# Two stacks of mixed attention, recurrent, convolution and feed-forward transformer layers

A Trainium2 kernel in Tile, and a series of changes to it. Each change is traced through the code, then its result is given.

The kernel keeps the activations feature-major in eight resident SBUF tiles `h` and runs two layers of a first block, then two layers of a second. Each projection loads weights by DMA, splits weights and inputs into high and low F32R parts on ScalarE and VectorE, and sums three products per chunk into one PSUM bank. The eight PSUM banks are divided among the tags mm, sc, tr, av and bc, and in two parts `bank` sends every second tr tile to bc. In the second block `STEPS2` fixes the order of index projections, top-k rounds, attention and convolution, with the top-k rounds drawn from the generator chain `bg`. Tile orders all reads and writes by their dependencies, and a new tile of a tag waits until a slot of that tag is free.

## The inputs

The reference program's inputs, by name, type and shape:

~~~text
x: float32 [1, 512, 1024]
meta_tokens: float32 [16, 1024]
norm_mix_g: float32 [2, 1024]
w_in: float32 [2, 1024, 2560]
q_norm_g: float32 [2, 64]
k_norm_g: float32 [2, 64]
lambda_q1: float32 [2, 64]
lambda_k1: float32 [2, 64]
lambda_q2: float32 [2, 64]
lambda_k2: float32 [2, 64]
subln_g: float32 [2, 128]
conv_w: float32 [2, 4, 512]
conv_b: float32 [2, 512]
w_rg: float32 [2, 8, 64, 64]
b_rg: float32 [2, 512]
w_ig: float32 [2, 8, 64, 64]
b_ig: float32 [2, 512]
lru_L: float32 [2, 512]
rec_norm_g: float32 [2, 512]
w_out: float32 [2, 1024, 1024]
norm_ffn_g: float32 [2, 1024]
w_gu: float32 [2, 1024, 5632]
w_down: float32 [2, 2816, 1024]
mem_2: float32 [1, 256, 1024]
positions_2: int32 [1, 512]
w_in_2: float32 [2, 1024, 2728]
conv_w_2: float32 [2, 3, 256]
rel_bias_2: float32 [2, 6, 192]
w_mix_out_2: float32 [2, 1024, 1024]
ln1_g_2: float32 [2, 1024]
ln1_b_2: float32 [2, 1024]
w_mq_2: float32 [2, 1024, 1024]
w_mkv_2: float32 [2, 1024, 2048]
w_mo_2: float32 [2, 1024, 1024]
ln2_g_2: float32 [2, 1024]
ln2_b_2: float32 [2, 1024]
w_ff1_2: float32 [2, 1024, 4096]
w_ff2_2: float32 [2, 4096, 1024]
ln3_g_2: float32 [2, 1024]
ln3_b_2: float32 [2, 1024]
~~~

## The kernel

This version passes the check below. Parts that the changes do not touch are left out, as marked.

~~~python
import itertools
import math
from contextlib import ExitStack
import concourse.bass as bass
import concourse.tile as tile
from concourse import mybir
from concourse._compat import with_exitstack
F32 = mybir.dt.float32
F32R = mybir.dt.float32r
BF = mybir.dt.bfloat16
I32 = mybir.dt.int32
AF = mybir.ActivationFunctionType
OP = mybir.AluOpType
AX = mybir.AxisListType
D = 1024
S = 512
NM = 16
T = S + NM
FF1 = 2816
FF2 = 4096
SWAP = [i + 8 if i < 8 else i - 8 if i < 16 else i for i in range(32)]
G_MIX, G_FFN, QG, KG, SUB, CW, CB, BRG, BIG, LRU, RECG, LAM = 0, 8, 16, 17, 18, 19, 35, 39, 43, 47, 51, 55
N_PAR1 = 59
C_ID, C_BLK, C_MASK = 0, 128, 130
C_COS = C_MASK + 240
C_SIN = C_COS + T
C_INV = C_SIN + T
N_CST = C_INV + 4
LN_G, LN_B, CW2 = 0, 24, 48
N_PAR2 = 54
ALPHA = 4.0 ** 0.25
TWO_PI = (6.28125, float.fromhex("0x1.fb4p-10"), 2 * math.pi - 6.28125 - float.fromhex("0x1.fb4p-10"))
SWAP4 = [i + 4 if i < 4 else i - 4 if i < 8 else i for i in range(32)]
RSQRT = (0.7235756368277992, -0.8286977591370136, 0.7162484347877347, -0.6910104446405826)
LOW = -1e30
TAKEN = -3e38
@with_exitstack
def both_blocks(ctx: ExitStack, tc: tile.TileContext, xT, cst, par1, w1in, w1out, w1gu, w1dn, wgate,
                memT, pos, par2, rel, w2in, w2mix, w2mq, w2mkv, w2mo, w2f1, w2f2, out):
    nc = tc.nc
    consts = ctx.enter_context(tc.tile_pool(name="consts", bufs=1))
    wpool = ctx.enter_context(tc.tile_pool(name="w", bufs=1))
    res = ctx.enter_context(tc.tile_pool(name="res", bufs=1))
    psum = ctx.enter_context(tc.tile_pool(name="psum", bufs=1, space=bass.MemoryType.PSUM))
    BANKS = {"mm": 3, "sc": 2, "tr": 1, "av": 1, "bc": 1}
    EXTRA = {"mix1": None, "ff1": None, "mix2": "tr", "cross": "tr", "ff2": None}
    extra, turns = None, {}
    ALL = [(0, 264), (264, 528)]
    REAL = [(16, 528)]
    h = []
    for k in range(8):
        h.append(res.tile([128, T], F32, name=f"h{k}"))
    cs = consts.tile([128, C_COS], F32)
    ct = consts.tile([128, N_CST - C_COS], F32)
    xa = [(res.tile([128, T], F32R, name=f"xh{k}"), res.tile([128, T], F32R, name=f"xl{k}")) for k in range(8)]
    ident = cs[:, C_ID:C_ID + 128]
    blk = cs[:, C_BLK:C_BLK + 2]
    ones = consts.tile([128, 128], F32)
    nc.vector.memset(ones, 1.0 / D)
    one2 = consts.tile([128, 2], F32)
    nc.vector.memset(one2, 1.0)
    ident_b = consts.tile([128, 128], BF)
    mask_b = consts.tile([128, 240], BF)
    cos1, sin1 = ct[:, :T], ct[:, T:2 * T]
    inv = ct[:, 2 * T:]
    def f(ap):
        return ap.bitcast(F32)
    def weight(src, kt=8):
        raw = wpool.tile([128, 8, 128], F32, name="wraw", bufs=3)
        nc.sync.dma_start(raw[:, :kt], src)
        hi = wpool.tile([128, 8, 128], F32R, name="whi", bufs=3)
        nc.scalar.copy(hi[:, :kt], raw[:, :kt])
        lo = wpool.tile([128, 8, 128], F32R, name="wlo", bufs=3)
        nc.vector.tensor_sub(lo[:, :kt], raw[:, :kt], f(hi[:, :kt]))
        return hi, lo
    def mm3(ps, wh, wl, xh, xl, first, last):
        nc.tensor.matmul(ps, wh, xh, start=first, stop=False)
        nc.tensor.matmul(ps, wh, xl, start=False, stop=False)
        nc.tensor.matmul(ps, wl, xh, start=False, stop=last)
    def bank(name):
        n = turns[name] = turns.get(name, 0) + 1
        if name == extra and n % (BANKS[name] + 1) == 0:
            name = "bc"
        return psum.tile([128, 512], F32, name=name, bufs=BANKS[name])
    def share(part):
        nonlocal extra
        extra = EXTRA[part]
    def proj(w, xs, spans):
        got = []
        for a, b in spans:
            ps = bank("mm")
            for k, (xh, xl) in enumerate(xs):
                mm3(ps[:, :b - a], w[0][:, k], w[1][:, k], xh[:, a:b], xl[:, a:b], k == 0, k == len(xs) - 1)
            got.append((ps[:, :b - a], a, b))
        return got
    def split(hi, lo, x):
        nc.scalar.copy(hi, x)
        nc.vector.tensor_sub(lo, x, f(hi))
    def pieces(p, hi, lo, scale):
        nc.scalar.activation(hi, p, AF.Copy, scale=scale)
        nc.vector.scalar_tensor_tensor(lo, p, scale, f(hi), op0=OP.mult, op1=OP.subtract)
    def rsqrt(pool, v, rows, n):
        y = pool.tile([128, 16], F32, name="nwy", bufs=3)
        t = pool.tile([128, 16], F32, name="nwt", bufs=3)
        v, y, t = v[:rows, :n], y[:rows, :n], t[:rows, :n]
        nc.vector.tensor_scalar(y.bitcast(I32), v.bitcast(I32), -0.5, 1597463007.0, op0=OP.mult, op1=OP.add)
        u = pool.tile([128, 16], F32, name="nwu", bufs=3)[:rows, :n]
        nc.vector.tensor_mul(t, y, y)
        nc.vector.tensor_mul(t, t, v)
        nc.vector.tensor_scalar(t, t, -1.0, RSQRT[0], op0=OP.add, op1=OP.mult)
        nc.vector.scalar_tensor_tensor(u, t, RSQRT[1], t, op0=OP.add, op1=OP.mult)
        nc.vector.scalar_tensor_tensor(u, u, RSQRT[2], t, op0=OP.add, op1=OP.mult)
        nc.vector.scalar_tensor_tensor(u, u, RSQRT[3], t, op0=OP.add, op1=OP.mult)
        nc.vector.scalar_tensor_tensor(y, u, 1.0, y, op0=OP.add, op1=OP.mult)
        return y
    def rnorm(pool, xs, a, b, rhs, n, eps):
        c = rhs.shape[1]
        ch = 88 if (b - a) % 88 == 0 else 128
        J = (b - a) // ch
        ps = bank("av")
        for j in range(J):
            for e, x in enumerate(xs):
                nc.tensor.matmul(ps[:ch, 2 * j:2 * j + 2], x[:, a + ch * j:a + ch * j + ch], rhs[:, :2], start=e == 0,
                                 stop=e == len(xs) - 1)
        v = pool.tile([128, 16], F32, name="nwv", bufs=3)
        nc.vector.tensor_scalar(v[:ch, :2 * J], ps[:ch, :2 * J], 1.0 / n, eps, op0=OP.mult, op1=OP.add)
        y = rsqrt(pool, v, ch, 2 * J)
        got = []
        per = J if J * ch <= 512 else J // 2
        if rhs is blk:
            rep = pool.tile([128, 12, 64], F32, name="nrep", bufs=1)
            nc.scalar.copy(rep[:ch, :2 * J], y[:, :, None].to_broadcast([ch, 2 * J, 64]))
        for j0 in range(0, J, per):
            ps = bank("bc")
            for j in range(j0, j0 + per):
                src = rep[:ch, 2 * j:2 * j + 2].rearrange("p a b -> p (a b)") if rhs is blk else \
                    y[:, 2 * j:2 * j + 1].to_broadcast([ch, 128])
                nc.tensor.transpose(ps[:, ch * (j - j0):ch * (j - j0 + 1)], src, ident[:ch, :ch])
            got.append((ps[:, :ch * per], a + ch * j0, a + ch * (j0 + per)))
        return got
    def sumsq(pool, tiles, a, b):
        acc = pool.tile([128, T], F32, name="ss_acc", bufs=1)
        sq = pool.tile([128, T], F32, name="ss_sq", bufs=1)
        for i, t in enumerate(tiles):
            o = sq if i else acc
            nc.gpsimd.tensor_mul(o[:, a:b], t[:, a:b], t[:, a:b])
            if i:
                nc.gpsimd.tensor_add(acc[:, a:b], acc[:, a:b], sq[:, a:b])
        return [acc]
    WOUT = ((0, 1, 2, 3, 4, 5, 6, 7),)
    PAIRS = 3
    TOPK = (1, 2, 3)
    STEPS2 = ('I', 'V', 'i1', 'i2', 'i3', 'Q1', 'Q0', 'K', 'Q2', 'C0', 'd0', 'A00', 'C1', 'A01', 'p', 'A10', 'A11', 'C2', 'v0', 'd2', 'v1', 'p', 'p', 'd3', 'A20', 'd1', 'A21')
    STEPS1 = ("q01", "a0", "q2", "a1", "g01", "q3", "a2", "g2", "a3", "g3")
    QROWS = [(0, 16)] + [(16 + 128 * i, 144 + 128 * i) for i in range(4)]
    KEYS = [128, 256, 384, 512, 528]
    for l in range(2):
        share("mix1")
        lam_init = 0.8 - 0.6 * math.exp(-0.3 * l)
        late = REAL if l == 1 else ALL
        l0 = late[0][0]
        with ExitStack() as lay:
            small = lay.enter_context(tc.tile_pool(name="small", bufs=1))
            par = small.tile([128, N_PAR1], F32)
            nc.sync.dma_start(par, par1[l])
            def col(c):
                return par[:, c:c + 1]
            def prep(gain, a, b):
                for k in range(8):
                    hi, lo = xa[k]
                    nc.scalar.activation(hi[:, a:b], h[k][:, a:b], AF.Copy, scale=col(gain + k))
                    nc.vector.scalar_tensor_tensor(lo[:, a:b], h[k][:, a:b], col(gain + k), f(hi[:, a:b]),
                                                   op0=OP.mult, op1=OP.subtract)
# ... lines 174 to 182 left out
            if l == 0:
                with tc.tile_pool(name="first", bufs=1) as fp:
                    acc = fp.tile([128, T], F32)
                    for k in range(8):
                        sq = fp.tile([128, T], F32, name="sq", bufs=3)
# ... lines 188 to 193 left out
            rbc = small.tile([128, T], F32, name="rbc", bufs=1)
            for p, a, b in rows:
                nc.scalar.copy(rbc[:, a:b], p)
            lt = small.tile([128, 8], F32)
# ... lines 198 to 205 left out
            gs = small.tile([128, 10], F32)
# ... lines 207 to 209 left out
            lc = small.tile([128, 9, 4], F32)
            L = par[:, LRU:LRU + 4]
# ... lines 212 to 226 left out
            with ExitStack() as mixer:
                actb = mixer.enter_context(tc.tile_pool(name="actb", bufs=1))
                at = mixer.enter_context(tc.tile_pool(name="at", bufs=1))
                with ExitStack() as recs:
                    rec = recs.enter_context(tc.tile_pool(name="rec", bufs=1, side="right"))
                    wg = wpool.tile([128, 8, 128], F32, name="wraw", bufs=3)
                    nc.sync.dma_start(wg, wgate[l])
                    wgh = rec.tile([128, 8, 128], F32R)
                    wgl = rec.tile([128, 8, 128], F32R)
# ... lines 236 to 239 left out
                    for i in range(4):
                        w = weight(w1in[l, 12 + i]) if i or w0 is None else w0
                        xr = rec.tile([128, T + 3], F32, name="xr", bufs=1)
# ... lines 243 to 245 left out
                        xc = rec.tile([128, T], F32, name="xc", bufs=1)
# ... lines 247 to 250 left out
                        xch = rec.tile([128, T], F32R, name="xch", bufs=1)
                        xcl = rec.tile([128, T], F32R, name="xcl", bufs=1)
                        split(xch, xcl, xc)
                        rg = rec.tile([128, T], F32, name="rg", bufs=1)
                        ig = rec.tile([128, T], F32, name="ig", bufs=1)
# ... lines 256 to 263 left out
                        d = rec.tile([128, T], F32, name="d", bufs=1)
# ... lines 265 to 273 left out
                        hh = at.tile([128, T], F32, name=f"hh{i}", bufs=1)
# ... lines 275 to 277 left out
                odd = odds.enter_context(tc.tile_pool(name="odd", bufs=1, side="right"))
                heads, mix = {}, [None] * 8
                def qkv(hd):
                    pool = at if hd % 2 == 0 else odd
                    qs = pool.tile([128, 2, T], F32R, name="qs", bufs=1)
                    k1 = pool.tile([128, 2, T], F32R, name="k1", bufs=1)
                    k2 = pool.tile([128, 2, T], F32R, name="k2", bufs=1)
                    for m, gain, spans in ((4 + hd, col(KG), ALL), (hd, gs[:, 0:1], late)):
                        w = weight(w1in[l, m])
                        raw = at.tile([128, T], F32, name="raw", bufs=3)
                        sq = at.tile([128, T], F32, name="sq", bufs=1)
# ... lines 289 to 298 left out
                        hi = at.tile([128, T], F32R, name="nh", bufs=1)
                        lo = at.tile([128, T], F32R, name="nl", bufs=1)
# ... lines 301 to 310 left out
                    raw = at.tile([128, T], F32, name="raw", bufs=3)
                    for p, a, b in proj(w, xa, ALL):
                        nc.vector.tensor_mul(raw[:, a:b], p, rbc[:, a:b])
                    vh = pool.tile([128, 5, 128], F32R, name="vh", bufs=1)
                    vl = pool.tile([128, 5, 128], F32R, name="vl", bufs=1)
# ... lines 316 to 326 left out
                def attend1(hd):
                    qs, k1, k2, vh, vl = heads[hd]
                    oT = at.tile([128, T], F32, name="oT", bufs=1)
                    sq = at.tile([128, T], F32, name="osq", bufs=1)
                    for grp in range(2):
# ... lines 332 to 334 left out
                        ath = at.tile([128, 5, 272], F32R, name="ath", bufs=1)
                        atl = at.tile([128, 5, 272], F32R, name="atl", bufs=1)
# ... lines 337 to 339 left out
                        for i in tiles:
# ... lines 341 to 345 left out
                            st = at.tile([128, 12], F32, name="st", bufs=3)
                            for c in range(2):
                                p = at.tile([128, T], F32, name="p", bufs=3)
# ... lines 349 to 396 left out
                    hi = actb.tile([128, T], F32R, name=f"bh{hd}")
                    lo = actb.tile([128, T], F32R, name=f"bl{hd}")
                    split(hi[:, l0:], lo[:, l0:], oT[:, l0:])
                    mix[hd] = hi, lo
                def gate(hd):
                    w = weight(w1in[l, 16 + hd])
                    gt = at.tile([128, T], F32, name="raw", bufs=3)
                    for p, a, b in proj(w, xa, late):
                        nc.vector.tensor_mul(gt[:, a:b], p, rbc[:, a:b])
                    nc.scalar.activation(gt[:, l0:], gt[:, l0:], AF.Gelu_apprx_tanh)
                    nc.vector.tensor_mul(hs[hd][:, l0:], hs[hd][:, l0:], gt[:, l0:])
                def recout():
                    rows = rnorm(small, sumsq(small, hs, l0, T), l0, T, one2, 512, 1e-6)
                    t2 = [at.tile([128, 2, T], F32R, name=n, bufs=1) for n in ("qs", "k1", "k2")]
                    t1 = [at.tile([128, 5, 128], F32R, name=n, bufs=1).rearrange("p a b -> p (a b)") for n in ("vh", "vl")]
                    spare = [t[:, e] for t in t2 for e in range(2)] + t1
                    for i in range(4):
                        for p, a, b in rows:
                            nc.vector.scalar_tensor_tensor(hs[i][:, a:b], hs[i][:, a:b], col(RECG + i), p, op0=OP.mult, op1=OP.mult)
                        hi, lo = spare[2 * i], spare[2 * i + 1]
                        split(hi[:, l0:T], lo[:, l0:T], hs[i][:, l0:])
                        mix[4 + i] = hi, lo
                def w_out(ks):
                    for m in range(8):
                        w = weight(w1out[l, m])
                        for a, b in late:
                            ps = bank("mm")
                            for k in ks:
                                mm3(ps[:, :b - a], w[0][:, k], w[1][:, k], mix[k][0][:, a:b], mix[k][1][:, a:b], k == ks[0],
                                    k == ks[-1])
                            nc.vector.tensor_add(h[m][:, a:b], h[m][:, a:b], ps[:, :b - a])
# ... lines 428 to 431 left out
                for ks in WOUT:
                    w_out(ks)
                odds.close()
            with ExitStack() as ffn:
                share("ff1")
                ff = ffn.enter_context(tc.tile_pool(name="ff", bufs=1))
                prep(G_FFN, l0, T)
                r2 = small.tile([128, T], F32, name="rbc", bufs=1)
                for p, a, b in rnorm(small, sumsq(small, h, l0, T), l0, T, one2, D, 1e-6):
                    nc.scalar.copy(r2[:, a:b], p)
                f0 = 0
                for nf in (8, 7, 7):
                    ys = []
                    for i in range(nf):
                        wg_ = weight(w1gu[l, 2 * (f0 + i)])
                        sg = ff.tile([128, T], F32, name="sg", bufs=3)
                        for p, a, b in proj(wg_, xa, late):
# ... lines 449 to 451 left out
                        su = ff.tile([128, T], F32, name="su", bufs=3)
# ... lines 453 to 455 left out
                        hi = ff.tile([128, T], F32R, name=f"yh{i}")
                        lo = ff.tile([128, T], F32R, name=f"yl{i}")
                        split(hi[:, l0:], lo[:, l0:], su[:, l0:])
                        ys.append((hi, lo))
                    for m in range(8):
                        w = weight(w1dn[l, m, :, f0:f0 + nf], nf)
                        for p, a, b in proj(w, ys, late):
                            nc.vector.tensor_add(h[m][:, a:b], h[m][:, a:b], p)
                    f0 += nf
    FULL = [(0, S)]
    HALF = [(0, 256), (256, 512)]
    QT = [(128 * i, 128 * i + 128) for i in range(4)]
    x2 = [(hi[:, :S], lo[:, :S]) for hi, lo in xa]
    def X(k, a, b):
        return h[k][:, NM + a:NM + b]
    def phase(nm, w, xs, evac, head=0, tail=0, after=None):
        def one(ms, spans):
            ws = {}
            for sp in spans:
                for m in ms:
                    if m not in ws:
                        ws[m] = weight(w(m))
                    for p, a, b in proj(ws[m], xs, [sp]):
                        evac(m, p, a, b)
                if after and ms and ms[-1] == nm - 1:
                    after(*sp)
        one(list(range(head)), HALF)
        for m in range(head, nm - tail):
            one([m], FULL)
        one(list(range(nm - tail, nm)), HALF)
    with ExitStack() as blk2:
        sm = blk2.enter_context(tc.tile_pool(name="sm", bufs=1))
        tabs = []
        with tc.tile_pool(name="tab", bufs=1) as tb:
            halfpi = tb.tile([128, 1], F32)
            nc.vector.memset(halfpi, math.pi / 2)
            pi = tb.tile([128, S], I32)
            nc.sync.dma_start(pi, bass.AP(tensor=pos.tensor, offset=pos.offset, ap=[[0, 128], [1, S]]))
            pf = tb.tile([128, S], F32)
            nc.vector.tensor_copy(pf, pi)
            for n in range(2):
                ang = tb.tile([128, S], F32, name="ang")
                tn = tb.tile([128, S], F32, name="tn")
                if n:
                    co = sm.tile([128, S], F32, name="co")
                    si = sm.tile([128, S], F32, name="si")
# ... lines 502 to 514 left out
        def parts(pool, name, shape=None, **kw):
            return (pool.tile(shape or [128, S], F32R, name=name + "h", **kw),
                    pool.tile(shape or [128, S], F32R, name=name + "l", **kw))
        def rope(p, a, b, tab, swap):
            co, si = tab
            t = sm.tile([128, S], F32, name="rt", bufs=1)
            u = sm.tile([128, S], F32, name="ru", bufs=1)
            nc.vector.stream_shuffle(t[:, a:b], p, swap)
            nc.vector.tensor_mul(u[:, a:b], p, co[:, a:b])
            nc.gpsimd.tensor_mul(t[:, a:b], t[:, a:b], si[:, a:b])
            nc.vector.tensor_add(u[:, a:b], u[:, a:b], t[:, a:b])
            return u[:, a:b]
        class Norm:
            def __init__(self, pool, g, b, xs, store=False):
                self.pool, self.g, self.b, self.xs, self.store = pool, g, b, xs, store
                self.acc = pool.tile([128, S], F32, name="acc")
            def add(self, m, p, a, b, first=True, last=True):
                if first:
                    nc.vector.scalar_tensor_tensor(X(m, a, b), X(m, a, b), ALPHA, p, op0=OP.mult, op1=OP.add)
                else:
                    nc.vector.tensor_add(X(m, a, b), X(m, a, b), p)
                if last:
                    if m == 0:
                        nc.gpsimd.tensor_copy(self.acc[:, a:b], X(m, a, b))
                    else:
                        nc.gpsimd.tensor_add(self.acc[:, a:b], self.acc[:, a:b], X(m, a, b))
            def finish(self, a, b):
                n = b - a
                mu = bank("bc")[:, :n]
                nc.tensor.matmul(mu, ones, self.acc[:, a:b], start=True, stop=True)
                pairs = []
                for k in range(8):
                    nc.vector.tensor_sub(X(k, a, b), X(k, a, b), mu)
                    sq = self.pool.tile([128, 256], F32, name=f"nsq{k}")
                    nc.scalar.activation(sq, X(k, a, b), AF.Square)
                    if k % 2 and k < 2 * PAIRS:
                        nc.gpsimd.tensor_add(sq, sq, pairs.pop())
                    pairs.append(sq)
                (rs, _, _), = rnorm(sm, pairs, 0, n, one2, D, 1e-5)
                for k in range(8):
                    bias = par[:, self.b + k:self.b + k + 1]
                    nc.vector.scalar_tensor_tensor(X(k, a, b), X(k, a, b), par[:, self.g + k:self.g + k + 1], rs,
                                                   op0=OP.mult, op1=OP.mult)
                    if self.xs:
                        hi, lo = self.xs[k]
                        nc.scalar.activation(hi[:, a:b], X(k, a, b), AF.Identity, bias=bias)
                        nc.vector.scalar_tensor_tensor(lo[:, a:b], X(k, a, b), bias, f(hi[:, a:b]), op0=OP.add, op1=OP.subtract)
                for k in range(8):
                    nc.scalar.activation(X(k, a, b), X(k, a, b), AF.Identity, bias=par[:, self.b + k:self.b + k + 1])
                    if self.store:
                        nc.sync.dma_start(out[k][:, a:b], X(k, a, b))
        for k in range(8):
            split(x2[k][0], x2[k][1], X(k, 0, S))
        for l in range(2):
            par = sm.tile([128, N_PAR2], F32, name="par2", bufs=2)
            nc.sync.dma_start(par, par2[l])
            share("mix2")
            keep = ExitStack()
            mixp = keep.enter_context(tc.tile_pool(name="mixp", bufs=1, side="right"))
            mixb = parts(mixp, "mb", [128, 6, S])
            mix = [None, None] + [(mixb[0][:, k], mixb[1][:, k]) for k in range(6)]
            with ExitStack() as mixer:
                mx = mixer.enter_context(tc.tile_pool(name="mx", bufs=1))
                dq = mx.tile([128, 6, S], F32R, name="dq")
                dk = parts(mx, "dk")
                dvv = parts(mx, "dvv", [128, 4, 128])
                iw = mx.tile([128, 4, 8], F32, name="iw")
                sc = [mx.tile([128, QT[i][1]], F32, name=f"isc{i}") for i in range(4)]
                nc.gpsimd.memset(sc[0][:, :128], 0.0)
                nc.gpsimd.memset(sc[0][:64, 64:128], LOW)
                idxs = ExitStack()
                idx = idxs.enter_context(tc.tile_pool(name="idx", bufs=1, side="right"))
                iq = idx.tile([128, 8, S], F32R, name="iq")
                ik = idx.tile([128, S], F32R, name="ik")
                nat, chk, ch = {}, {}, None
                def win(m):
                    return w2in[l, m]
                def natural():
                    return parts(mx, "n", bufs=1)
                def transposed(raw, n):
                    ps = bank("tr")
                    for j in range(4):
                        nc.tensor.transpose(ps[:, 128 * j:128 * j + n], raw[:n, QT[j][0]:QT[j][1]], ident[:n, :n])
                    return ps.rearrange("p (j c) -> p j c", j=4)
                def attend(ps, nk, bias, dst):
                    st = mx.tile([128, 4], F32, name="st", bufs=4)
                    p = mx.tile([128, S + 2], F32, name="p", bufs=2)
                    nc.vector.tensor_tensor_reduce(p[:, :nk], ps[:, :nk], bias, scale=-1.0, scalar=3.4e38, op0=OP.add,
                                                   op1=OP.min, accum_out=st[:, 0:1])
                    nc.scalar.activation(p[:, :nk], p[:, :nk], AF.Exp, bias=st[:, 0:1], scale=-1.0, accum_out=st[:, 1:2])
                    nc.vector.reciprocal(st[:, 2:3], st[:, 1:2])
                    nc.scalar.activation(p[:, :nk], p[:, :nk], AF.Copy, scale=st[:, 2:3])
                    turn(p, nk, dst)
                def turn(p, nk, dst):
                    ps = bank("tr")
                    for j in range(nk // 128):
                        nc.tensor.transpose(ps[:, 128 * j:128 * j + 128], p[:, 128 * j:128 * j + 128], ident)
                    split(dst[0], dst[1], ps[:, :nk].rearrange("p (j c) -> p j c", c=128))
                def scores(q, k1, k2, n):
                    ps = bank("sc")
                    n = max(n, 256)
                    nc.tensor.matmul(ps[:, :n], q, k1[:, :n], start=True, stop=False)
                    nc.tensor.matmul(ps[:, :n], q, k2[:, :n], start=False, stop=True)
                    return ps
                def index_in(m, p, a, b):
                    u = rope(p, a, b, tabs[1], SWAP4)
                    if a == 0:
                        nat[m] = natural()
                    hi, lo = nat[m][0][:, a:b], nat[m][1][:, a:b]
                    if m < 2:
                        split(hi, lo, u)
                        for e in range(4):
                            for o, t in ((0, hi), (32, lo), (64, hi), (96, lo)):
                                nc.sync.dma_start(f(iq[o:o + 32, 4 * m + e, a:b]), f(t[32 * e:32 * e + 32]))
                    else:
                        nc.scalar.copy(hi, u)
                        nc.scalar.copy(ik[:64, a:b], u[:64])
                        nc.vector.tensor_sub(ik[64:, a:b], u[64:], f(hi[64:]))
                def I():
                    phase(3, win, x2, index_in)
                def V():
                    w = weight(win(3))
                    raw = sm.tile([128, S], F32, name="rt", bufs=1)
                    for p, a, b in proj(w, x2, FULL):
                        nc.scalar.copy(raw[:72], p[:72])
                    p3 = transposed(raw, 72)
                    for o in (0, 64):
                        split(dvv[0][:, :, o:o + 64], dvv[1][:, :, o:o + 64], p3[:, :, :64])
                    nc.vector.tensor_scalar(iw, p3[:, :, 64:72], 8.0 ** -0.5, None, op0=OP.mult)
                def indexer(i):
                    q0, q1 = QT[i]
                    for hd in range(8):
                        ps = bank("sc")
                        nc.tensor.matmul(ps[:, :q1], iq[:, hd, q0:q1], ik[:, :q1], start=True, stop=True)
                        rl = mx.tile([128, S + 2], F32, name="p", bufs=2)
# ... lines 650 to 656 left out
                def topk(i):
                    n = QT[i][1]
                    for r in range(16):
                        m8 = mx.tile([128, 8], F32, name="m8", bufs=4)
                        nc.vector.max(m8, sc[i][:, :n])
                        nc.vector.match_replace(sc[i][:, :n], m8, sc[i][:, :n], TAKEN)
                        if r % 4 == 3:
                            yield
                    nc.vector.tensor_scalar(sc[i][:, :n], sc[i][:, :n], TAKEN / 2, LOW, op0=OP.is_gt, op1=OP.mult)
                    ready.add(i)
                    yield
                ready = {0}
                bg = itertools.chain(*(topk(i) for i in TOPK))
                def stack(dst, hi, lo):
                    for e in range(2):
                        nc.sync.dma_start(f(dst[e][:64]), f(hi[64 * e:64 * e + 64]))
                        nc.sync.dma_start(f(dst[e][64:]), f(lo[64 * e:64 * e + 64]))
                def K():
                    w = weight(win(4))
                    for p, a, b in proj(w, x2, FULL):
                        split(dk[0], dk[1], rope(p, a, b, tabs[0], SWAP))
                def Q(k):
                    w = weight(win(5 + k))
                    for p, a, b in proj(w, x2, FULL):
                        hi, lo = natural()
                        pieces(rope(p, a, b, tabs[0], SWAP), hi, lo, 0.125)
                        stack([dq[:, 2 * k], dq[:, 2 * k + 1]], hi, lo)
# ... lines 684 to 698 left out
                def open_ch():
                    idxs.close()
                    return keep.enter_context(tc.tile_pool(name="ch", bufs=1, side="right"))
                def C(pr):
                    ks = [[ch.tile([128, S], F32R, name=n, bufs=3) for n in ("ck1", "ck2", "cq")] for e in range(2)]
# ... lines 704 to 715 left out
                    raw = sm.tile([128, S], F32, name="rt", bufs=1)
# ... lines 717 to 721 left out
                def A(pr, e):
# ... lines 723 to 725 left out
                    bt = mx.tile([128, S], F32, name="bt", bufs=1)
# ... lines 727 to 744 left out
                def conv(n):
                    u = mx.tile([128, S + 2], F32, name="p", bufs=2)
                    y = sm.tile([128, S], F32, name="rt", bufs=1)
# ... lines 748 to 755 left out
                    for j in (1, 2):
                        nc.vector.scalar_tensor_tensor(y, u[:, j:j + S], par[:, CW2 + 2 * j + n:CW2 + 2 * j + n + 1], y,
                                                       op0=OP.mult, op1=OP.add)
                    w = weight(win(19 + 3 * n))
                    for p, a, b in proj(w, x2, FULL):
                        nc.vector.tensor_mul(y, y, p)
                    mix[n] = [ch.tile([128, S], F32R, name=t, bufs=3) for t in (("ck1", "ck2") if n else ("cq", "ck2"))]
                    split(mix[n][0], mix[n][1], y)
                run = {"I": I, "V": V, "i": indexer, "K": K, "Q": Q, "d": dsa, "C": C, "A": A, "v": conv,
                       "p": lambda: next(bg, None)}
                for step in STEPS2:
                    if step[0] in "CAv" and ch is None:
                        ch = open_ch()
                    run[step[0]](*(int(c) for c in step[1:]))
            share("cross")
            cross = ExitStack()
            kvp = cross.enter_context(tc.tile_pool(name="kvp", bufs=1))
            mems = ExitStack()
            mp = mems.enter_context(tc.tile_pool(name="mp", bufs=1))
            ln = Norm(mp, LN_G, LN_B, x2)
            phase(8, lambda m: w2mix[l, m], mix, ln.add, tail=3, after=ln.finish)
            mem = [parts(mp, f"mem{k}", [128, 256]) for k in range(8)]
            for k in range(8):
                mr = kvp.tile([128, 256], F32, name="mr", bufs=2)
                nc.sync.dma_start(mr, memT[k])
                split(mem[k][0], mem[k][1], mr)
            mk = [parts(kvp, f"mk{k}", [128, 256]) for k in range(8)]
            mv = parts(kvp, "mv", [128, 2, D])
            for m in range(8):
                w = weight(w2mkv[l, m])
                for p, a, b in proj(w, mem, [(0, 256)]):
                    split(mk[m][0], mk[m][1], p)
            for c in range(4):
                pss = [bank("mm")[:, :256] for _ in range(2)]
                for e in range(2):
                    w = [t.rearrange("p a b -> p (a b)").rearrange("p (a b) -> p a b", b=256) for t in weight(w2mkv[l, 8 + 2 * c + e])]
                    for j, ps in enumerate(pss):
                        for k in range(4):
                            hi, lo = mem[4 * e + k]
                            mm3(ps, hi[:, QT[j][0]:QT[j][1]], lo[:, QT[j][0]:QT[j][1]], w[0][:, k], w[1][:, k],
                                e + k == 0, e + k == 4)
                for j, ps in enumerate(pss):
                    o = slice(256 * c, 256 * c + 256)
                    split(mv[0][:, j, o], mv[1][:, j, o], ps)
            mems.close()
            keep.close()
            with cross:
                cr = cross.enter_context(tc.tile_pool(name="cr", bufs=1))
                mop = cross.enter_context(tc.tile_pool(name="mop", bufs=1, side="right"))
                mo = [parts(mop, f"mo{k}") for k in range(8)]
                def heads(m, p, a, b):
                    if m % 2 == 0 and a == 0:
                        qs[m] = parts(cr, "mq0", bufs=2)
                        qs[m + 1] = parts(cr, "mq1", bufs=2)
                    pieces(p, qs[m][0][:, a:b], qs[m][1][:, a:b], 1.0 / 16)
                    if m % 2 and b == S:
                        head_(m // 2)
                def head_(hd):
                    aT = parts(cr, "ma", [128, 2, S])
                    for i in range(4):
# ... lines 816 to 820 left out
                        st = cr.tile([128, 4], F32, name="st", bufs=4)
                        p = cr.tile([128, 256], F32, name="p", bufs=3)
# ... lines 823 to 827 left out
                    for e in range(2):
                        ps = bank("av")
                        o = slice(256 * hd + 128 * e, 256 * hd + 128 * e + 128)
                        for j in range(2):
                            mm3(ps, mv[0][:, j, o], mv[1][:, j, o], aT[0][:, j], aT[1][:, j], j == 0, j == 1)
                        split(mo[2 * hd + e][0], mo[2 * hd + e][1], ps)
                qs = {}
                phase(8, lambda m: w2mq[l, m], x2, heads, head=2)
                ln = Norm(mop, LN_G + 8, LN_B + 8, x2)
                phase(8, lambda m: w2mo[l, m], mo, ln.add, tail=3, after=ln.finish)
            with ExitStack() as ffn:
                share("ff2")
                ff = ffn.enter_context(tc.tile_pool(name="ff", bufs=1))
                ln = Norm(ff, LN_G + 16, LN_B + 16, x2 if l == 0 else None, l == 1)
                for part in range(4):
                    ys = [parts(ff, f"y{i}") for i in range(8)]
                    def up(m, p, a, b):
                        r = ff.tile([128, S], F32, name="r", bufs=3)
                        nc.scalar.activation(r[:, a:b], p, AF.Relu)
                        nc.gpsimd.tensor_mul(r[:, a:b], r[:, a:b], r[:, a:b])
                        split(ys[m][0][:, a:b], ys[m][1][:, a:b], r[:, a:b])
                    phase(8, lambda m: w2f1[l, 8 * part + m], x2, up, head=0 if part else 3)
                    phase(8, lambda m: w2f2[l, m, :, 8 * part:8 * part + 8], ys,
                          lambda m, p, a, b: ln.add(m, p, a, b, part == 0, part == 3),
                          tail=3 if part == 3 else 0, after=ln.finish if part == 3 else None)
def _tiles(w):
    import numpy as np
    L, K, N = w.shape
    return np.ascontiguousarray(w.reshape(L, K // 128, 128, N // 128, 128).transpose(0, 3, 2, 1, 4))
def _values(w):
    import numpy as np
    L, K, N = w.shape
    return np.ascontiguousarray(w.reshape(L, 2, 4, 128, N // 256, 256).transpose(0, 4, 1, 3, 2, 5)).reshape(L, N // 128, 128, 8, 128)
def _cols(v, n):
    L = v.shape[0]
    return v.reshape(L, n, 128).transpose(0, 2, 1)
def _second_in(w):
    import numpy as np
    offs = np.cumsum((0, 256, 256, 256, 384, 64, 64, 256, 32, 8, 384, 384, 384))
    cb, cc, ch, dq, dk, dv, iq, ik, iw, cq, ck, cv = (w[:, :, a:b] for a, b in zip(offs[:-1], offs[1:]))
    got = [iq, ik, ik, ik, ik, dv, iw, np.zeros((2, D, 56), w.dtype), dk, dk, dq]
    for p in range(3):
        got += [t[:, :, 128 * p:128 * p + 128] for t in (ck, cq, cv)]
    for p in range(2):
        got += [t[:, :, 128 * p:128 * p + 128] for t in (cc, ch, cb)]
    return np.concatenate(got, 2)
def kernel(**inputs):
# ... lines 875 to 920 left out
    for n in range(3):
        par2[:, :, LN_G + 8 * n:LN_G + 8 * n + 8] = _cols(i[f"ln{n + 1}_g_2"], 8)
        par2[:, :, LN_B + 8 * n:LN_B + 8 * n + 8] = _cols(i[f"ln{n + 1}_b_2"], 8)
    par2[:, :, CW2:CW2 + 6] = _cols(i["conv_w_2"].reshape(2, 768), 6)
    far = np.arange(128)[:, None] - np.arange(S)[None, :] + 384
    rel = np.ascontiguousarray(i["rel_bias_2"][:, :, np.clip(far, -63, 128) + 63])
    arrays = {
        "xT": xT, "cst": cst, "par1": par, "w1in": _tiles(i["w_in"]), "w1out": _tiles(i["w_out"]), "w1gu": gu,
        "w1dn": _tiles(i["w_down"]), "wgate": wgate,
        "memT": np.ascontiguousarray(i["mem_2"][0].T.reshape(8, 128, 256)), "pos": i["positions_2"], "par2": par2, "rel": rel,
        "w2in": _tiles(_second_in(i["w_in_2"])), "w2mix": _tiles(i["w_mix_out_2"]), "w2mq": _tiles(i["w_mq_2"]),
        "w2mkv": np.concatenate([_tiles(i["w_mkv_2"][:, :, :D]), _values(i["w_mkv_2"][:, :, D:])], 1), "w2mo": _tiles(i["w_mo_2"]), "w2f1": _tiles(i["w_ff1_2"]),
        "w2f2": _tiles(i["w_ff2_2"]),
    }
    nc = _bacc.Bacc("TRN2", target_bir_lowering=False, num_devices=1)
    args = []
    for name, a in arrays.items():
        args.append(nc.dram_tensor(name, a.shape, mybir.dt.from_np(a.dtype), kind="ExternalInput").ap())
    args.append(nc.dram_tensor("out_0_dram", (8, 128, S), F32, kind="ExternalOutput").ap())
    with _tile.TileContext(nc) as tc:
        both_blocks(tc, *args)
    r = _run(nc, [arrays], core_ids=[0])
# ... lines 943 to 945 left out
~~~

## The check

Each version is built for the chip and then run in the instruction-level simulator with its race detector on. The run must end, and the outputs must be finite and agree with the reference within bounds. A version can fail by a data race (a PSUM bank conflict among them), a semaphore race, a deadlock, NaN or inf, wrong values, a read of memory that it has not written, or a refusal by the build. The simulator fills memory that was never written with NaN and refuses most reads of bytes that still belong to an earlier tile. Tile gives a tile its slot at its first write; tiles of one tag take their slots in the order in which the code first writes them, while other ready work may be reordered; a deadlock over slots is found when the kernel is built.

## Change 1, to the kernel above

~~~diff
--- before.py
+++ after.py
@@ -31,7 +31,6 @@
 ALPHA = 4.0 ** 0.25
 TWO_PI = (6.28125, float.fromhex("0x1.fb4p-10"), 2 * math.pi - 6.28125 - float.fromhex("0x1.fb4p-10"))
 SWAP4 = [i + 4 if i < 4 else i - 4 if i < 8 else i for i in range(32)]
-RSQRT = (0.7235756368277992, -0.8286977591370136, 0.7162484347877347, -0.6910104446405826)
 LOW = -1e30
 TAKEN = -3e38
 @with_exitstack
@@ -104,14 +103,10 @@
         t = pool.tile([128, 16], F32, name="nwt", bufs=3)
         v, y, t = v[:rows, :n], y[:rows, :n], t[:rows, :n]
         nc.vector.tensor_scalar(y.bitcast(I32), v.bitcast(I32), -0.5, 1597463007.0, op0=OP.mult, op1=OP.add)
-        u = pool.tile([128, 16], F32, name="nwu", bufs=3)[:rows, :n]
-        nc.vector.tensor_mul(t, y, y)
-        nc.vector.tensor_mul(t, t, v)
-        nc.vector.tensor_scalar(t, t, -1.0, RSQRT[0], op0=OP.add, op1=OP.mult)
-        nc.vector.scalar_tensor_tensor(u, t, RSQRT[1], t, op0=OP.add, op1=OP.mult)
-        nc.vector.scalar_tensor_tensor(u, u, RSQRT[2], t, op0=OP.add, op1=OP.mult)
-        nc.vector.scalar_tensor_tensor(u, u, RSQRT[3], t, op0=OP.add, op1=OP.mult)
-        nc.vector.scalar_tensor_tensor(y, u, 1.0, y, op0=OP.add, op1=OP.mult)
+        for _ in range(3):
+            nc.vector.tensor_mul(t, y, y)
+            nc.vector.scalar_tensor_tensor(t, t, -0.5, v, op0=OP.mult, op1=OP.mult)
+            nc.vector.scalar_tensor_tensor(y, t, 1.5, y, op0=OP.add, op1=OP.mult)
         return y
     def rnorm(pool, xs, a, b, rhs, n, eps):
         c = rhs.shape[1]
@@ -148,7 +143,6 @@
                 nc.gpsimd.tensor_add(acc[:, a:b], acc[:, a:b], sq[:, a:b])
         return [acc]
     WOUT = ((0, 1, 2, 3, 4, 5, 6, 7),)
-    PAIRS = 3
     TOPK = (1, 2, 3)
     STEPS2 = ('I', 'V', 'i1', 'i2', 'i3', 'Q1', 'Q0', 'K', 'Q2', 'C0', 'd0', 'A00', 'C1', 'A01', 'p', 'A10', 'A11', 'C2', 'v0', 'd2', 'v1', 'p', 'p', 'd3', 'A20', 'd1', 'A21')
     STEPS1 = ("q01", "a0", "q2", "a1", "g01", "q3", "a2", "g2", "a3", "g3")
@@ -545,11 +539,12 @@
                 pairs = []
                 for k in range(8):
                     nc.vector.tensor_sub(X(k, a, b), X(k, a, b), mu)
-                    sq = self.pool.tile([128, 256], F32, name=f"nsq{k}")
+                    sq = self.pool.tile([128, 256], F32, name=f"nsq{k % 2}", bufs=4 if k % 2 else 2)
                     nc.scalar.activation(sq, X(k, a, b), AF.Square)
-                    if k % 2 and k < 2 * PAIRS:
-                        nc.gpsimd.tensor_add(sq, sq, pairs.pop())
-                    pairs.append(sq)
+                    if k % 2:
+                        nc.gpsimd.tensor_add(sq, sq, prev)
+                        pairs.append(sq)
+                    prev = sq
                 (rs, _, _), = rnorm(sm, pairs, 0, n, one2, D, 1e-5)
                 for k in range(8):
                     bias = par[:, self.b + k:self.b + k + 1]
@@ -559,8 +554,7 @@
                         hi, lo = self.xs[k]
                         nc.scalar.activation(hi[:, a:b], X(k, a, b), AF.Identity, bias=bias)
                         nc.vector.scalar_tensor_tensor(lo[:, a:b], X(k, a, b), bias, f(hi[:, a:b]), op0=OP.add, op1=OP.subtract)
-                for k in range(8):
-                    nc.scalar.activation(X(k, a, b), X(k, a, b), AF.Identity, bias=par[:, self.b + k:self.b + k + 1])
+                    nc.scalar.activation(X(k, a, b), X(k, a, b), AF.Identity, bias=bias)
                     if self.store:
                         nc.sync.dma_start(out[k][:, a:b], X(k, a, b))
         for k in range(8):
@@ -781,22 +775,20 @@
                 split(mem[k][0], mem[k][1], mr)
             mk = [parts(kvp, f"mk{k}", [128, 256]) for k in range(8)]
             mv = parts(kvp, "mv", [128, 2, D])
-            for m in range(8):
+            for m in range(16):
                 w = weight(w2mkv[l, m])
                 for p, a, b in proj(w, mem, [(0, 256)]):
-                    split(mk[m][0], mk[m][1], p)
-            for c in range(4):
-                pss = [bank("mm")[:, :256] for _ in range(2)]
-                for e in range(2):
-                    w = [t.rearrange("p a b -> p (a b)").rearrange("p (a b) -> p a b", b=256) for t in weight(w2mkv[l, 8 + 2 * c + e])]
-                    for j, ps in enumerate(pss):
-                        for k in range(4):
-                            hi, lo = mem[4 * e + k]
-                            mm3(ps, hi[:, QT[j][0]:QT[j][1]], lo[:, QT[j][0]:QT[j][1]], w[0][:, k], w[1][:, k],
-                                e + k == 0, e + k == 4)
-                for j, ps in enumerate(pss):
-                    o = slice(256 * c, 256 * c + 256)
-                    split(mv[0][:, j, o], mv[1][:, j, o], ps)
+                    if m < 8:
+                        split(mk[m][0], mk[m][1], p)
+                    else:
+                        mr = kvp.tile([128, 256], F32, name="mr", bufs=2)
+                        nc.scalar.copy(mr, p)
+                        ps = bank("tr")
+                        for j in range(2):
+                            nc.tensor.transpose(ps[:, 128 * j:128 * j + 128], mr[:, QT[j][0]:QT[j][1]], ident)
+                        p3 = ps[:, :256].rearrange("p (j c) -> p j c", j=2)
+                        o = slice(128 * (m - 8), 128 * (m - 7))
+                        split(mv[0][:, :, o], mv[1][:, :, o], p3)
             mems.close()
             keep.close()
             with cross:
@@ -854,10 +846,6 @@
     import numpy as np
     L, K, N = w.shape
     return np.ascontiguousarray(w.reshape(L, K // 128, 128, N // 128, 128).transpose(0, 3, 2, 1, 4))
-def _values(w):
-    import numpy as np
-    L, K, N = w.shape
-    return np.ascontiguousarray(w.reshape(L, 2, 4, 128, N // 256, 256).transpose(0, 4, 1, 3, 2, 5)).reshape(L, N // 128, 128, 8, 128)
 def _cols(v, n):
     L = v.shape[0]
     return v.reshape(L, n, 128).transpose(0, 2, 1)
@@ -929,7 +917,7 @@
         "w1dn": _tiles(i["w_down"]), "wgate": wgate,
         "memT": np.ascontiguousarray(i["mem_2"][0].T.reshape(8, 128, 256)), "pos": i["positions_2"], "par2": par2, "rel": rel,
         "w2in": _tiles(_second_in(i["w_in_2"])), "w2mix": _tiles(i["w_mix_out_2"]), "w2mq": _tiles(i["w_mq_2"]),
-        "w2mkv": np.concatenate([_tiles(i["w_mkv_2"][:, :, :D]), _values(i["w_mkv_2"][:, :, D:])], 1), "w2mo": _tiles(i["w_mo_2"]), "w2f1": _tiles(i["w_ff1_2"]),
+        "w2mkv": _tiles(i["w_mkv_2"]), "w2mo": _tiles(i["w_mo_2"]), "w2f1": _tiles(i["w_ff1_2"]),
         "w2f2": _tiles(i["w_ff2_2"]),
     }
     nc = _bacc.Bacc("TRN2", target_bir_lowering=False, num_devices=1)
~~~

The change computes rsqrt with three Newton steps, pairs all eight squares in Norm.finish through tags nsq0 and nsq1, merges the bias loop, and builds mv by projecting and transposing. Two things are to be checked: whether the four nsq1 tiles in pairs keep their contents until rnorm's matmuls have read them, and whether each transposed chunk lands in mv in the layout that its reader expects.

In `finish` the four even k take tag `nsq0` with two buffers and the four odd k take `nsq1` with four. Each odd turn adds `prev` into `sq` and appends `sq`, so `pairs` ends with k = 1, 3, 5 and 7, one per `nsq1` slot. `rnorm` reads them as `xs` in its matmuls, over two chunks of 128 columns. A fifth `nsq1` tile is asked for only in the next `finish`, and those matmuls wait for nothing written there. The four tiles keep their contents until they are read.

For m = 8 to 15, `proj` leaves 128 value features on the partitions and 256 memory rows along the free side. The two transposes put the rows of block j on the partitions, and `p3` makes j the second dimension. The split writes columns `slice(128 * (m - 8), 128 * (m - 7))` of `mv`. The reader takes `mv[0][:, j, o]` as lhsT; the Trainium skill (TensorE: Matmul & The Clock Gate) gives lhsT.T @ rhs. That contracts memory rows and leaves features, so the layout is the expected one.

Verdict: it passes the check.

Result: the version passed the check.

## Change 2, on top of change 1

~~~diff
--- before.py
+++ after.py
@@ -40,10 +40,8 @@
     consts = ctx.enter_context(tc.tile_pool(name="consts", bufs=1))
     wpool = ctx.enter_context(tc.tile_pool(name="w", bufs=1))
     res = ctx.enter_context(tc.tile_pool(name="res", bufs=1))
-    psum = ctx.enter_context(tc.tile_pool(name="psum", bufs=1, space=bass.MemoryType.PSUM))
-    BANKS = {"mm": 3, "sc": 2, "tr": 1, "av": 1, "bc": 1}
-    EXTRA = {"mix1": None, "ff1": None, "mix2": "tr", "cross": "tr", "ff2": None}
-    extra, turns = None, {}
+    BANKS = {"mix1": (3, 2, 1, 1, 1), "ff1": (3, 2, 1, 1, 1), "mix2": (2, 2, 2, 1, 1), "cross": (3, 2, 1, 1, 1), "ff2": (3, 2, 1, 1, 1)}
+    psums, psum, banks = ExitStack(), None, None
     ALL = [(0, 264), (264, 528)]
     REAL = [(16, 528)]
     h = []
@@ -77,13 +75,12 @@
         nc.tensor.matmul(ps, wh, xl, start=False, stop=False)
         nc.tensor.matmul(ps, wl, xh, start=False, stop=last)
     def bank(name):
-        n = turns[name] = turns.get(name, 0) + 1
-        if name == extra and n % (BANKS[name] + 1) == 0:
-            name = "bc"
-        return psum.tile([128, 512], F32, name=name, bufs=BANKS[name])
+        return psum.tile([128, 512], F32, name=name, bufs=banks[name])
     def share(part):
-        nonlocal extra
-        extra = EXTRA[part]
+        nonlocal psum, banks
+        psums.close()
+        psum = psums.enter_context(tc.tile_pool(name=part, bufs=1, space=bass.MemoryType.PSUM))
+        banks = dict(zip(("mm", "sc", "tr", "av", "bc"), BANKS[part]))
     def proj(w, xs, spans):
         got = []
         for a, b in spans:
@@ -143,8 +140,9 @@
                 nc.gpsimd.tensor_add(acc[:, a:b], acc[:, a:b], sq[:, a:b])
         return [acc]
     WOUT = ((0, 1, 2, 3, 4, 5, 6, 7),)
-    TOPK = (1, 2, 3)
-    STEPS2 = ('I', 'V', 'i1', 'i2', 'i3', 'Q1', 'Q0', 'K', 'Q2', 'C0', 'd0', 'A00', 'C1', 'A01', 'p', 'A10', 'A11', 'C2', 'v0', 'd2', 'v1', 'p', 'p', 'd3', 'A20', 'd1', 'A21')
+    TOPK = (3, 2, 1)
+    STEPS2 = ("I", "V", "i3", "i2", "i1", "K", "p", "Q0", "p", "Q1", "p", "Q2", "p", "d0", "C0", "A00", "A01", "C1", "A10", "A11",
+              "C2", "A20", "A21", "d3", "v0", "d2", "v1", "d1")
     STEPS1 = ("q01", "a0", "q2", "a1", "g01", "q3", "a2", "g2", "a3", "g3")
     QROWS = [(0, 16)] + [(16 + 128 * i, 144 + 128 * i) for i in range(4)]
     KEYS = [128, 256, 384, 512, 528]
@@ -842,6 +840,7 @@
                     phase(8, lambda m: w2f2[l, m, :, 8 * part:8 * part + 8], ys,
                           lambda m, p, a, b: ln.add(m, p, a, b, part == 0, part == 3),
                           tail=3 if part == 3 else 0, after=ln.finish if part == 3 else None)
+    psums.close()
 def _tiles(w):
     import numpy as np
     L, K, N = w.shape
~~~

The change gives every part its own PSUM pool, which share opens after closing the last one, and reorders TOPK and STEPS2. Two things are to be checked: whether every PSUM tile of a closing pool has had its last use in the code before share is called, and whether each dsa step finds its sc tile finished by topk in the new order.

`bank` tiles are handed on whole or as views, and in the printed lines each is read before its part ends. In mix1, `rows` is copied into `rbc`, and `w_out` ends in a `tensor_add` into `h`. In ff1, `r2` takes the norm and the down projection adds `p` into `h`. In mix2, `turn` and `conv` end in `split`, and `mix` holds SBUF tiles of `mixp` and `ch`. In cross and ff2, `finish` reads `mu` and `rs` inside its own body. Nothing of a closed pool is used after `share`. Each row of `BANKS` sums to eight tiles of 2048 bytes per partition, which is all of PSUM.

`topk(i)` yields after each fourth of its 16 rounds, and a fifth draw applies the `LOW` mask before `ready.add(i)`. Membership in `ready` therefore means a finished tile, and Tile orders later reads behind that mask. `bg` now finishes 3, 2, 1, and the steps come as d0, d3, d2, d1, with `ready` starting at `{0}`. All of i3, i2, i1 precede the first p. Four p steps replace three among fifteen draws. In the version it starts from, d2 came after a single p and still passed, so code whose lines are left out must itself draw what is missing. Finishing never rested on p alone, and the two orders agree.

Verdict: it passes the check.

Result: the version passed the check.

## Change 3, on top of change 2

~~~diff
--- before.py
+++ after.py
@@ -40,8 +40,11 @@
     consts = ctx.enter_context(tc.tile_pool(name="consts", bufs=1))
     wpool = ctx.enter_context(tc.tile_pool(name="w", bufs=1))
     res = ctx.enter_context(tc.tile_pool(name="res", bufs=1))
-    BANKS = {"mix1": (3, 2, 1, 1, 1), "ff1": (3, 2, 1, 1, 1), "mix2": (2, 2, 2, 1, 1), "cross": (3, 2, 1, 1, 1), "ff2": (3, 2, 1, 1, 1)}
-    psums, psum, banks = ExitStack(), None, None
+    BANKS1 = {"mm": 3, "sc": 2, "tr": 1, "av": 1, "bc": 1}
+    BANKS2 = {"mm": 2, "sc": 2, "tr": 2, "av": 1, "bc": 1}
+    psums = ExitStack()
+    psum = psums.enter_context(tc.tile_pool(name="psum", bufs=1, space=bass.MemoryType.PSUM))
+    banks = BANKS1
     ALL = [(0, 264), (264, 528)]
     REAL = [(16, 528)]
     h = []
@@ -76,11 +79,6 @@
         nc.tensor.matmul(ps, wl, xh, start=False, stop=last)
     def bank(name):
         return psum.tile([128, 512], F32, name=name, bufs=banks[name])
-    def share(part):
-        nonlocal psum, banks
-        psums.close()
-        psum = psums.enter_context(tc.tile_pool(name=part, bufs=1, space=bass.MemoryType.PSUM))
-        banks = dict(zip(("mm", "sc", "tr", "av", "bc"), BANKS[part]))
     def proj(w, xs, spans):
         got = []
         for a, b in spans:
@@ -147,7 +145,6 @@
     QROWS = [(0, 16)] + [(16 + 128 * i, 144 + 128 * i) for i in range(4)]
     KEYS = [128, 256, 384, 512, 528]
     for l in range(2):
-        share("mix1")
         lam_init = 0.8 - 0.6 * math.exp(-0.3 * l)
         late = REAL if l == 1 else ALL
         l0 = late[0][0]
@@ -425,7 +422,6 @@
                     w_out(ks)
                 odds.close()
             with ExitStack() as ffn:
-                share("ff1")
                 ff = ffn.enter_context(tc.tile_pool(name="ff", bufs=1))
                 prep(G_FFN, l0, T)
                 r2 = small.tile([128, T], F32, name="rbc", bufs=1)
@@ -454,6 +450,9 @@
                         for p, a, b in proj(w, ys, late):
                             nc.vector.tensor_add(h[m][:, a:b], h[m][:, a:b], p)
                     f0 += nf
+    psums.close()
+    psum = ctx.enter_context(tc.tile_pool(name="psum2", bufs=1, space=bass.MemoryType.PSUM))
+    banks = BANKS2
     FULL = [(0, S)]
     HALF = [(0, 256), (256, 512)]
     QT = [(128 * i, 128 * i + 128) for i in range(4)]
@@ -560,7 +559,6 @@
         for l in range(2):
             par = sm.tile([128, N_PAR2], F32, name="par2", bufs=2)
             nc.sync.dma_start(par, par2[l])
-            share("mix2")
             keep = ExitStack()
             mixp = keep.enter_context(tc.tile_pool(name="mixp", bufs=1, side="right"))
             mixb = parts(mixp, "mb", [128, 6, S])
@@ -759,7 +757,6 @@
                     if step[0] in "CAv" and ch is None:
                         ch = open_ch()
                     run[step[0]](*(int(c) for c in step[1:]))
-            share("cross")
             cross = ExitStack()
             kvp = cross.enter_context(tc.tile_pool(name="kvp", bufs=1))
             mems = ExitStack()
@@ -826,7 +823,6 @@
                 ln = Norm(mop, LN_G + 8, LN_B + 8, x2)
                 phase(8, lambda m: w2mo[l, m], mo, ln.add, tail=3, after=ln.finish)
             with ExitStack() as ffn:
-                share("ff2")
                 ff = ffn.enter_context(tc.tile_pool(name="ff", bufs=1))
                 ln = Norm(ff, LN_G + 16, LN_B + 16, x2 if l == 0 else None, l == 1)
                 for part in range(4):
@@ -840,7 +836,6 @@
                     phase(8, lambda m: w2f2[l, m, :, 8 * part:8 * part + 8], ys,
                           lambda m, p, a, b: ln.add(m, p, a, b, part == 0, part == 3),
                           tail=3 if part == 3 else 0, after=ln.finish if part == 3 else None)
-    psums.close()
 def _tiles(w):
     import numpy as np
     L, K, N = w.shape
~~~

The change replaces the pool per part by two PSUM pools, psum with BANKS1 for the first block and psum2 with BANKS2 for the second. Two things are to be checked: whether two mm banks suffice for all mm tiles live at once in the second block, and whether every tile of psum has had its last use before psums.close() and bank then allocates from psum2.

`proj` takes one mm tile per span. In the second block `phase` passes `[sp]`, `V`, `K`, `Q` and `conv` pass `FULL`, and the `w2mkv` loop passes `[(0, 256)]`, so these calls hold one tile each. The reader follows in the loop body: `ln.add`, `up`, `pieces`, `split`, `rope`, `nc.vector.tensor_mul` or `nc.scalar.copy`, and `heads` calls `head_` only after `pieces`. No such reader waits for a later mm tile. `BANKS2` equals the mix2 row of the version it starts from, so only cross and ff2 drop from three banks to two, and two suffice.

`psums.close()` stands after the first block's `for l` loop. By then `rows` is copied into `rbc`, the ff1 norm into `r2`, and the last projection is read by `nc.vector.tensor_add(h[m][:, a:b], h[m][:, a:b], p)`. What follows uses `h` and `xa`, which are SBUF tiles. `bank` looks up `psum` and `banks` at each call, and `both_blocks` itself rebinds them, so later tiles come from psum2. The Trainium skill (PSUM — Partial Sum Buffer) gives eight 2 KiB banks, and both dictionaries sum to eight.

Verdict: it passes the check.

Result: the version passed the check.

## Change 4, on top of change 1

~~~diff
--- before.py
+++ after.py
@@ -41,8 +41,8 @@
     wpool = ctx.enter_context(tc.tile_pool(name="w", bufs=1))
     res = ctx.enter_context(tc.tile_pool(name="res", bufs=1))
     psum = ctx.enter_context(tc.tile_pool(name="psum", bufs=1, space=bass.MemoryType.PSUM))
-    BANKS = {"mm": 3, "sc": 2, "tr": 1, "av": 1, "bc": 1}
-    EXTRA = {"mix1": None, "ff1": None, "mix2": "tr", "cross": "tr", "ff2": None}
+    BANKS = {"mm": 2, "xx": 1, "sc": 2, "tr": 1, "av": 1, "bc": 1}
+    EXTRA = {"mix1": "mm", "ff1": "mm", "mix2": "tr", "cross": "mm", "ff2": "mm"}
     extra, turns = None, {}
     ALL = [(0, 264), (264, 528)]
     REAL = [(16, 528)]
@@ -79,7 +79,7 @@
     def bank(name):
         n = turns[name] = turns.get(name, 0) + 1
         if name == extra and n % (BANKS[name] + 1) == 0:
-            name = "bc"
+            name = "xx"
         return psum.tile([128, 512], F32, name=name, bufs=BANKS[name])
     def share(part):
         nonlocal extra
@@ -143,8 +143,9 @@
                 nc.gpsimd.tensor_add(acc[:, a:b], acc[:, a:b], sq[:, a:b])
         return [acc]
     WOUT = ((0, 1, 2, 3, 4, 5, 6, 7),)
-    TOPK = (1, 2, 3)
-    STEPS2 = ('I', 'V', 'i1', 'i2', 'i3', 'Q1', 'Q0', 'K', 'Q2', 'C0', 'd0', 'A00', 'C1', 'A01', 'p', 'A10', 'A11', 'C2', 'v0', 'd2', 'v1', 'p', 'p', 'd3', 'A20', 'd1', 'A21')
+    TOPK = (3, 2, 1)
+    STEPS2 = ("I", "V", "i3", "i2", "i1", "K", "p", "Q0", "p", "Q1", "p", "Q2", "p", "d0", "C0", "A00", "A01", "C1", "A10", "A11",
+              "C2", "A20", "A21", "d3", "v0", "d2", "v1", "d1")
     STEPS1 = ("q01", "a0", "q2", "a1", "g01", "q3", "a2", "g2", "a3", "g3")
     QROWS = [(0, 16)] + [(16 + 128 * i, 144 + 128 * i) for i in range(4)]
     KEYS = [128, 256, 384, 512, 528]
~~~

The change takes one bank from mm as a separate tag xx, which bank lends to mm or tr according to the part, and reorders TOPK and STEPS2. Two things are to be checked: whether mm and tr tiles placed in xx are released before the next tile there must be written, and whether each dsa step finds its sc tile finished by topk in the new order.

`turns` counts requests per name. Where `extra` is mm, each third request goes to `xx` and the other two to mm's two banks, so any three consecutive requests can be live together. `proj` holds at most two, one per span of `ALL`, and its caller's loop reads each before the next `proj`; the next `xx` request comes three turns on. In mix2 each second tr goes to `xx`. `turn` ends in `split`, and `V` reads `p3` into `dvv` and `iw`, so the readers stand before the next tr request. There `phase`, `V`, `K`, `Q` and `conv` ask for one mm tile at a time. In the printed lines every borrower of `xx` is released by readers that need no later one, and the tags sum to eight banks.

`topk(i)` needs five draws from `bg`: four of four rounds, then the `LOW` mask followed by `ready.add(i)`. A tile in `ready` is therefore finished. `bg` now completes 3, 2, 1, and `STEPS2` asks d0, d3, d2, d1, with `ready` starting at `{0}`. The steps i3, i2, i1 precede every p. Four p steps stand where three did among fifteen draws. In the version it starts from, d2 came after a single p and still passed, so code whose lines are left out must itself draw what is missing. The order of filling matches the order of asking.

Verdict: it passes the check.

Result: the version passed the check.

## Change 5, to the kernel above

~~~diff
--- before.py
+++ after.py
@@ -148,7 +148,7 @@
                 nc.gpsimd.tensor_add(acc[:, a:b], acc[:, a:b], sq[:, a:b])
         return [acc]
     WOUT = ((0, 1, 2, 3, 4, 5, 6, 7),)
-    PAIRS = 3
+    PAIRS, HEADI = 4, 3
     TOPK = (1, 2, 3)
     STEPS2 = ('I', 'V', 'i1', 'i2', 'i3', 'Q1', 'Q0', 'K', 'Q2', 'C0', 'd0', 'A00', 'C1', 'A01', 'p', 'A10', 'A11', 'C2', 'v0', 'd2', 'v1', 'p', 'p', 'd3', 'A20', 'd1', 'A21')
     STEPS1 = ("q01", "a0", "q2", "a1", "g01", "q3", "a2", "g2", "a3", "g3")
@@ -563,8 +563,9 @@
                     nc.scalar.activation(X(k, a, b), X(k, a, b), AF.Identity, bias=par[:, self.b + k:self.b + k + 1])
                     if self.store:
                         nc.sync.dma_start(out[k][:, a:b], X(k, a, b))
-        for k in range(8):
-            split(x2[k][0], x2[k][1], X(k, 0, S))
+        for a, b in HALF:
+            for k in range(8):
+                split(x2[k][0][:, a:b], x2[k][1][:, a:b], X(k, a, b))
         for l in range(2):
             par = sm.tile([128, N_PAR2], F32, name="par2", bufs=2)
             nc.sync.dma_start(par, par2[l])
@@ -623,15 +624,15 @@
                     hi, lo = nat[m][0][:, a:b], nat[m][1][:, a:b]
                     if m < 2:
                         split(hi, lo, u)
-                        for e in range(4):
-                            for o, t in ((0, hi), (32, lo), (64, hi), (96, lo)):
-                                nc.sync.dma_start(f(iq[o:o + 32, 4 * m + e, a:b]), f(t[32 * e:32 * e + 32]))
+                        for e in range(4) if b == S else ():
+                            for o, t in ((0, nat[m][0]), (32, nat[m][1]), (64, nat[m][0]), (96, nat[m][1])):
+                                nc.sync.dma_start(f(iq[o:o + 32, 4 * m + e]), f(t[32 * e:32 * e + 32]))
                     else:
                         nc.scalar.copy(hi, u)
                         nc.scalar.copy(ik[:64, a:b], u[:64])
                         nc.vector.tensor_sub(ik[64:, a:b], u[64:], f(hi[64:]))
                 def I():
-                    phase(3, win, x2, index_in)
+                    phase(3, win, x2, index_in, head=HEADI)
                 def V():
                     w = weight(win(3))
                     raw = sm.tile([128, S], F32, name="rt", bufs=1)
@@ -773,7 +774,7 @@
             mems = ExitStack()
             mp = mems.enter_context(tc.tile_pool(name="mp", bufs=1))
             ln = Norm(mp, LN_G, LN_B, x2)
-            phase(8, lambda m: w2mix[l, m], mix, ln.add, tail=3, after=ln.finish)
+            phase(8, lambda m: w2mix[l, m], mix, ln.add, tail=2, after=ln.finish)
             mem = [parts(mp, f"mem{k}", [128, 256]) for k in range(8)]
             for k in range(8):
                 mr = kvp.tile([128, 256], F32, name="mr", bufs=2)
~~~

The change splits x2 in halves, runs the index projections of I in halves through HEADI, sends iq full-width, pairs all squares and shortens one tail. Two things are to be checked: whether natural() can supply slots for nat[0], nat[1] and nat[2] while each awaits its second half, and whether the iq DMAs read nat tiles only once both halves are written.

`natural()` is `parts(mx, "n", bufs=1)`, so `nh` and `nl` have one slot each. `one([0, 1, 2], HALF)` calls `index_in` for m = 0, 1, 2 on the first half before any second half. `nat[0]` takes the slots and is last read by its DMAs under `b == S`, so it holds them across the calls for m = 1 and m = 2.

For m = 1, `rope` finishes `u` in the only `ru` slot, but `split` cannot write the new `nh`, so `u` is not released. For m = 2, `stream_shuffle` fills the only `rt` slot, and then `nc.vector.tensor_mul(u[:, a:b], p, co[:, a:b])` waits for `ru`, so that `rt` is held too. The second half of m = 0 needs the next `rt`, and tiles of one tag are first written in code order. `nat[0]` thus waits for `rt`, `rt` for `ru`, `ru` for `nh`, and `nh` for `nat[0]`: a deadlock at build.

The iq DMAs follow the second `split` and name `nat[m]`, so Tile would order them behind both halves. They are never reached. Splitting `x2` over `HALF` writes the same columns and is harmless.

Verdict: it deadlocks.

Result: the version deadlocked.

~~~text
DeadlockException: Deadlock detected!
Tile cah_13728 (needed by I-13730, InstMemset from kernel.py::734) is waiting for a slot of tag 'cah' (without tag= or offset=, a tile's tag is its name) of pool 'mx' (bufs=1); all of that tag's slots are held by cah_13664.
Tile cal_13729 (needed by I-13731, InstMemset from kernel.py::734) is waiting for a slot of tag 'cal' (without tag= or offset=, a tile's tag is its name) of pool 'mx' (bufs=1); all of that tag's slots are held by cal_13665.
Tile bt_13932 (needed by I-13933, InstDMACopy from kernel.py::728) is waiting for a slot of tag 'bt' (without tag= or offset=, a tile's tag is its name) of pool 'mx' (bufs=1); all of that tag's slots are held by bt_13661.
[cut]
~~~
